# A change to a kernel

A Trainium2 kernel in raw Bass. Each change is traced through the code before it is run; then its result is given, and at the end why.

## The inputs

From the reference program:

~~~python
D_MODEL = 1024
BATCH = 1
SEQ = 512
DEPTH = 2
CHUNK = 64
EPS = 1e-6
ROPE_THETA = 10000.0
MASK_VALUE = -1e30
A_HEADS = 8
A_KV_HEADS = 2
A_HEAD_DIM = 64
A_WIDTH = A_HEADS * A_HEAD_DIM
A_KV_WIDTH = A_KV_HEADS * A_HEAD_DIM
WINDOW = 128
WINDOW_CHUNKS = WINDOW // CHUNK
B_GROUPS = 8
B_GROUP_DIM = 64
B_WIDTH = B_GROUPS * B_GROUP_DIM
B_BLOCK = 128
C_HEADS = 4
C_KEY_DIM = 128
C_VAL_DIM = 128
C_WIDTH = C_HEADS * C_KEY_DIM
N_BRANCH = 3
BRANCH_WIDTH = 512
IN_SIZES = (A_WIDTH, A_KV_WIDTH, A_KV_WIDTH, A_WIDTH,
            B_WIDTH, B_WIDTH, B_WIDTH,
            C_WIDTH, C_WIDTH, C_WIDTH, C_WIDTH,
            N_BRANCH * D_MODEL)
IN_WIDTH = sum(IN_SIZES)
SPLIT_IDX = tuple(int(i) for i in np.cumsum(IN_SIZES)[:-1])
kernel_name = "hybrid_swa_gmlp_hgrn2_block"
_drawn_inputs = setup_inputs
def setup_inputs(seed: int = 0) -> dict:
    key = jax.random.key(seed)
    ks = jax.random.split(key, 16)
    f32 = jnp.float32
    x = jax.random.normal(ks[0], (BATCH, SEQ, D_MODEL), f32)
    offsets = jax.random.randint(ks[1], (BATCH, 1), 0, 1024, dtype=jnp.int32)
    positions = (offsets + jnp.arange(SEQ, dtype=jnp.int32)[None, :]).astype(jnp.int32)
    w_in = jax.random.normal(ks[2], (DEPTH, D_MODEL, IN_WIDTH), f32) * D_MODEL ** -0.5
    b_merge = jax.random.normal(ks[3], (DEPTH, N_BRANCH, D_MODEL), f32) * 0.1
    w_branch = jax.random.normal(ks[4], (DEPTH, N_BRANCH, BRANCH_WIDTH, D_MODEL), f32) * BRANCH_WIDTH ** -0.5
    w_out = jax.random.normal(ks[5], (DEPTH, D_MODEL, D_MODEL), f32) * (0.5 * D_MODEL ** -0.5)
    norm_g = 1.0 + 0.05 * jax.random.normal(ks[6], (DEPTH, D_MODEL), f32)
    final_g = 1.0 + 0.05 * jax.random.normal(ks[7], (D_MODEL,), f32)
    attn_sinks = 0.5 * jax.random.normal(ks[8], (DEPTH, A_HEADS), f32)
    sp_w = jax.random.normal(ks[9], (DEPTH, B_GROUPS, B_BLOCK, B_BLOCK), f32) * (0.5 * B_BLOCK ** -0.5)
    sp_b = 1.0 + 0.1 * jax.random.normal(ks[10], (DEPTH, B_GROUPS, B_BLOCK), f32)
    sp_ln_g = 1.0 + 0.05 * jax.random.normal(ks[11], (DEPTH, B_WIDTH), f32)
    sp_ln_b = 0.05 * jax.random.normal(ks[12], (DEPTH, B_WIDTH), f32)
    hgrn_lb = jax.random.normal(ks[13], (DEPTH, C_WIDTH), f32)
    hgrn_norm_g = 1.0 + 0.05 * jax.random.normal(ks[14], (DEPTH, C_WIDTH), f32)
    return {"x": x, "positions": positions, "w_in": w_in, "b_merge": b_merge,
            "w_branch": w_branch, "w_out": w_out, "norm_g": norm_g, "final_g": final_g,
            "attn_sinks": attn_sinks, "sp_w": sp_w, "sp_b": sp_b, "sp_ln_g": sp_ln_g,
            "sp_ln_b": sp_ln_b, "hgrn_lb": hgrn_lb, "hgrn_norm_g": hgrn_norm_g}
def setup_inputs(seed=0):
    import zlib
    import numpy as np
    out = dict(_drawn_inputs(seed))
    spreads = {}
    factors = {'b_merge': 5.188,
     'attn_sinks': 62.35,
     'sp_b': 3.819,
     'sp_ln_g': 21.896,
     'sp_ln_b': 22.33,
     'hgrn_norm_g': 5.009}
    for name, (base, spread) in spreads.items():
        noise = np.random.default_rng([zlib.crc32(name.encode()), seed]).standard_normal(out[name].shape)
        drawn = base * np.exp(spread * noise) if base else spread * noise
        out[name] = __import__('jax').numpy.asarray(drawn.astype(out[name].dtype))
    for name, factor in factors.items():
        out[name] = (out[name] * factor).astype(out[name].dtype)
    return out
~~~

## The kernel

This version passes the check below. Parts that the changes do not touch are left out, as marked.

~~~python
from contextlib import ExitStack
import numpy as np
import concourse.bass as bass
from concourse import mybir
DEPTH, T, D = 2, 512, 1024
P = 128
KT = D // P
TB = T // P
A_HEADS, HD = 8, 64
EPS = 1e-6
ROPE_THETA = 10000.0
MASK_VALUE = -1e30
# ... lines 13 to 15 left out
KB = 1024
# ... lines 17 to 51 left out
NJP = 3
WB, RB = 2, 3
def constants():
# ... lines 55 to 65 left out
                masks[i, b * s:(b + 1) * s] = 1
    o = P + MASKS
    freq = np.float32(ROPE_THETA) ** (-np.arange(0, HD, 2, dtype=np.float32) / np.float32(HD))
# ... lines 69 to 75 stand in the diff
    ACT = mybir.ActivationFunctionType
    AX = mybir.AxisListType.X
    SCALE = HD ** -0.5
    NC_ = consts.shape[1]
    ctx = ExitStack()
    with ctx:
# ... lines 82 to 88 left out
        XT = at("xT", [P, KT, T], region(16))
        HH = at("h_hi", [P, KT, T], r_hh := region(16), f32r)
        HL = at("h_lo", [P, KT, T], region(16), f32r)
        r_raw = region(8 * RB)
        RAW = at("w_raw", [P, RB, KT * UC], r_raw)
        WLO = at("w_lo", [P, RB, KT * UC], r_raw, f32r)
        WHI = at("w_hi", [P, WB, KT * UC], region(8 * WB), f32r)
# ... lines 96 to 110 left out
        YH = at("y_hi", [P, KT, T], r_scr, f32r)
        YL = at("y_lo", [P, KT, T], r_scr + 16 * KB, f32r)
        GM = at("merge_gate", [P, 2, 2, T], r_scr + 32 * KB)
        XTOK = at("x_tokens", [P, TB, D], r_scr)
# ... lines 115 to 126 left out
        SS = at("sum_sq", [P, T], base[0] - 2 * KB)
# ... lines 128 to 132 left out
        TP = at("product", [P, 2, T], r_at)
# ... lines 134 to 139 left out
        TT = at("full", [P, 2, T], r_tt := region(4))
        KS = at("k_groups_swapped", [P, T], r_tt + 2 * KB)
        CST = at("consts", [P, NC_], region(NC_ * 4 / KB))
# ... lines 143 to 150 left out
        VL = small[:, 0:96].rearrange("p (l c) -> p l c", l=2)
# ... lines 152 to 155 left out
        MV = small[:, 240:248].rearrange("p (b s) -> p b s", b=4)
# ... lines 157 to 159 left out
        RT = small[:, 254:258]
        XS = at("x_stats", [P, TB, KT // 2, 6], r_tt + 2 * KB)
        MS = small[:, 306:310]
# ... lines 163 to 178 left out
        ID = CST[:, 0:P]
# ... lines 180 to 186 left out
        PJ = [ctx.enter_context(nc.psum_tensor(f"pj{b}", [P, T], f32)) for b in range(NJP)]
        M = [ctx.enter_context(nc.psum_tensor(f"mx{b}", [P, T], f32)) for b in range(5)]
        def sem(name):
            return ctx.enter_context(nc.semaphore(name))
# ... lines 191 to 201 left out
        def lsem(name):
            s = sem(name)
# ... lines 204 to 207 left out
        raw_in = [sem(f"raw_in{b}") for b in range(RB)]
        rawx_in = [sem(f"rawx_in{o}") for o in range(2)]
        w_hi, w_lo, w_lo_vec = sem("w_hi"), sem("w_lo"), sem("w_lo_vec")
        vec_step, act_step = sem("vec_step"), sem("act_step")
# ... lines 212 to 219 left out
        rope_done, k_swapped = lsem("rope_done"), lsem("k_swapped")
# ... lines 221 to 235 left out
        sq_ready, ss_added = sem("sq_ready"), sem("ss_added")
        xg_hi, xg_lo = sem("xg_hi"), sem("xg_lo")
        ss_ready = sem("ss_ready")
        x_in = [sem(f"x_in{j}") for j in range(KT // 2)]
# ... lines 240 to 246 stand in the diff
        p_bounds = sem("p_bounds")
        p_ms, p_root, p_rstd, p_diag = sem("p_ms"), sem("p_root"), sem("p_rstd"), sem("p_diag")
        vecT_done, p_diff, p_exp, p_trig, p_sin = sem("vecT_done"), sem("p_diff"), sem("p_exp"), sem("p_trig"), sem("p_sin")
        fg_in = sem("fg_in")
        o_done, o_sq, o_base, o_gain, o_rstd = (sem(n) for n in ("o_done", "o_sq", "o_base", "o_gain", "o_rstd"))
        xk_done, xk_evac, o_sum, o_root = sem("xk_done"), sem("xk_evac"), sem("o_sum"), sem("o_root")
        o_low, o_high, out_sent = sem("o_low"), sem("o_high"), sem("out_sent")
# ... lines 254 to 262 left out
        def out_bank(j):
            return (M[0:4] + PJ + M[4:])[j]
        def bank_of(n):
            return M[n] if n < 2 else PJ[n % NJP]
# ... lines 267 to 278 left out
        def unit_load(v):
# ... lines 280 to 288 left out
            if kind == "out":
                return (buf, w_out[layer, :, i * UC:(i + 1) * UC].rearrange("(k p) c -> p k c", p=P))
# ... lines 291 to 297 left out
        def rows_of(v, half):
            kn = 4 if UNITS[v % NU][0] == "mix" else KT
            return slice(half * kn // 2, (half + 1) * kn // 2), slice(0, UC)
        def raw_part(v, half):
            k, c = rows_of(v, half)
            return raw_of(v).rearrange("p (k c) -> p k c", c=UC)[:, k, c]
        def hi_part(v, half):
            k, c = rows_of(v, half)
            if v >= LAST_OUT:
                o = v - LAST_OUT
                return WOH[o // 2][:, k, o % 2 * UC:o % 2 * UC + UC]
            return WHI[:, v % WB, :].rearrange("p (k c) -> p k c", c=UC)[:, k, c]
        def lo_part(v, half):
            k, c = rows_of(v, half)
            if v >= LAST_OUT:
                o = v - LAST_OUT
                return WOL[o // 2][:, k, o % 2 * UC:o % 2 * UC + UC]
            return WLO[:, slot(v), :].rearrange("p (k c) -> p k c", c=UC)[:, k, c]
# ... lines 316 to 322 left out
                eng.wait_ge(rawx_in[v - LAST_OUT], 16)
            else:
                eng.wait_ge(raw_in[slot(v)], loads(v))
# ... lines 326 to 350 stand in the diff
                sp.dma_start(LNB[:, :], sp_ln_b[layer].partition_broadcast(P)).then_inc(side_in, 16)
                for g in range(2):
                    sp.dma_start(SPB[g * HD:(g + 1) * HD, :, :],
                                 sp_b[layer].rearrange("(c g) t -> g c t", g=2)[g].partition_broadcast(HD))\
                      .then_inc(side_in, 16)
                sp.dma_start(SK, attn_sinks[layer].partition_broadcast(P)).then_inc(side_in, 16)
            for v in range(RB, DEPTH * NU):
                if v == LAST_OUT:
                    sp.wait_ge(state_ready, counted(1)(state_ready, 2))
                elif v == LAST_OUT + 1:
                    sp.wait_ge(pj_done, NJ + JOBS_TO[UNITS.index(("mix", 9))])
                else:
                    sp.wait_ge(pj_done, jobs_to(max(w for w in range(v) if slot(w) == slot(v))))
                load_weights(sp, v)
                if v % NU == UNITS.index(("ag", 0)):
                    sp.wait_ge(pv_done, counted(v // NU)(pv_done, A_HEADS // 2))
                    sp.dma_start(WT[:, :, :], sp_w[v // NU]).then_inc(wT_in, 16)
                if v == RB + 1:
                    sp.wait_ge(p_trig, 1)
# ... lines 370 to 372 left out
                if v == LAST_OUT - NU // 2:
                    sp.wait_ge(rope_done, counted(1)(rope_done, 5))
                    sp.dma_start(FGB[:, :], final_g.partition_broadcast(P)).then_inc(fg_in, 16)
            for tb in range(TB):
                rows = slice(tb * P, (tb + 1) * P)
                sp.wait_ge(o_low, tb + 1)
                sp.dma_start(out[0, rows, 0:T], OUTL[:, tb, :]).then_inc(out_sent, 16)
                sp.wait_ge(o_high, tb + 1)
                sp.dma_start(out[0, rows, T:D], OUTH[:, tb, :]).then_inc(out_sent, 16)
# ... lines 382 to 396 stand in the diff
            pe.wait_ge(fill_done, 1)
            warm(4)
            pe.wait_ge(cst_in, 16)
# ... lines 400 to 407 stand in the diff
            def program(layer):
                upto = counted(layer)
                def operands(n):
# ... lines 411 to 416 left out
                    if kind == "out":
                        return bank_of(n), wh, wl, YH, YL, KT
                    return bank_of(n), wh, wl, HH, HL, KT
                def claim(n, layer):
                    u, t = JOBS[n]
                    if t == 0 and layer * NU + u == 0:
                        pe.wait_ge(quarter_lo, 1)
                    elif t == 0:
                        pe.wait_ge(w_lo, layer * NU + u + 1)
# ... lines 426 to 432 left out
                def project_both(n, layer):
                    claim(n, layer)
# ... lines 435 to 446 stand in the diff
                        if n == 0:
                            pe.wait_ge(xg_lo, layer * KT + k + 1)
                        else:
                            pe.wait_ge(y_lo, upto(y_lo, k + 1))
                        for t in range(2):
                            bank, wh, wl, ah, al, kn = operands(n + t)
                            c = slice(t * P, (t + 1) * P)
                            last = three(bank[:, :], wh[:, k, c], wl[:, k, c], ah[:, k, :], al[:, k, :],
                                         k == 0, k == KT - 1)
                            if k == KT - 1:
                                last.then_inc(pj_done, 1)
                def project(n, layer):
# ... lines 459 to 462 left out
                    if kind in ("ci", "bv"):
                        for b in range(2):
                            tok = slice((2 * t + b) * P, (2 * t + b + 1) * P)
                            for k in range(KT):
                                last = three(bank[:, b * UC:(b + 1) * UC], ah[:, k, tok], al[:, k, tok],
                                             wh[:, k, :], wl[:, k, :], k == 0, k == KT - 1)
# ... lines 469 to 477 left out
                def transpose_values():
                    evacuated(pe, V_JOB, layer)
                    for tb in range(TB):
# ... lines 481 to 488 stand in the diff
                    for tb in range(TB):
                        q0 = tb * P
# ... lines 491 to 501 left out
                def transpose_probs(j):
                    pe.wait_ge(probs_ready, upto(probs_ready, j + 1))
                    for half in range(2):
                        for tb in range(TB):
                            last = pe.transpose(M[half][:, tb * P:(tb + 1) * P], PR[:, half, tb, :], ID)
# ... lines 507 to 644 left out
                def out_tokens():
                    for j in range(2 * TB):
# ... lines 647 to 650 left out
                        if j % TB == 0:
                            pe.wait_ge(w_lo, LAST_OUT + 2 * half + 2)
                            pe.wait_ge(w_lo_vec, LAST_OUT + 2 * half + 2)
                        def add_y(j, k):
                            rows = slice(j % TB * P, (j % TB + 1) * P)
                            last = three(out_bank(j)[:, :], YH[:, k, rows], YL[:, k, rows], WOH[j // TB][:, k, :],
                                         WOL[j // TB][:, k, :], k == 0, k == KT - 1)
                            if k == KT - 1:
                                last.then_inc(o_done, 1)
                        if j == 0:
                            for k in range(KT):
# ... lines 662 to 664 left out
                        elif j > 1:
                            for k in range(KT):
                                add_y(j, k)
                for n in range(NJ):
                    if n == FIRST[("out", 0)] and layer == DEPTH - 1:
                        out_tokens()
                        break
                    if n in (0, FIRST[("out", 0)]):
# ... lines 673 to 683 stand in the diff
                                             start=True, stop=True)
                        last.then_inc(norm_sum, 1)
                    if n == 0 and layer > 0:
# ... lines 687 to 697 left out
        def _(act):
# ... lines 699 to 703 left out
            act.dma_start(VN[:, :], norm_g.rearrange("l (k p) -> (l k) p", p=P)).then_inc(norm_in, 16)
            act.dma_start(VR[0:48, :], b_merge.rearrange("l n (k p) -> (l n k) p", p=P)).then_inc(vec_in, 16)
            act.dma_start(VR[48:56, :], hgrn_norm_g.rearrange("l (k p) -> (l k) p", p=P)).then_inc(vec_in, 16)
            act.dma_start(VR[56:64, :], hgrn_lb.rearrange("l (k p) -> (l k) p", p=P)).then_inc(vec_in, 16)
            def scaled_hi(k, layer):
                return act.activation(HH[:, k, :], XT[:, k, :], ACT.Copy, scale=VL[:, layer, k:k + 1])
            def split_half(v, half):
                act.activation(hi_part(v, half), raw_part(v, half), ACT.Copy).then_inc(w_hi, 1)
            def split_hi(v):
# ... lines 713 to 716 left out
                    act.wait_ge(pj_done, jobs_to(LAST_OUT - 3))
                elif v >= WB:
                    act.wait_ge(pj_done, jobs_to(v - WB))
# ... lines 720 to 730 stand in the diff
            def quarter(q):
                act.wait_ge(first_in[q], 16)
                k = slice(2 * q, 2 * q + 2)
                buf = raw_of(0).rearrange("p (k c) -> p k c", c=UC)
                out_ = WHI[:, 0, :].rearrange("p (k c) -> p k c", c=UC)
                act.activation(out_[:, k, :], buf[:, k, :], ACT.Copy).then_inc(w_hi if q else quarter_hi, 1)
            first_h(0)
            quarter(0)
            first_h(1)
# ... lines 740 to 760 stand in the diff
            def program(layer):
                upto = counted(layer)
                bm, hng, lb, oml, noml = vectors(layer)
                def evac(n):
# ... lines 765 to 772 left out
                    if kind in ("q", "k"):
                        r = ROPE_JOBS.index(n)
                        if r >= 3:
                            act.wait_ge(rope_done, upto(rope_done, r - 2))
                        for a in range(0, P, HD):
                            b, c = a + HD // 2, a + HD
                            act.activation(QS[a:b, r % 3, :], src[b:c], ACT.Copy)
                            act.activation(QS[b:c, r % 3, :], src[a:b], ACT.Copy)
                        act.activation(QR[:, r % 3, :], src, ACT.Copy).then_inc(done, 1)
                    elif kind == "v":
                        act.activation(VF[:, :], src, ACT.Copy).then_inc(done, 1)
                    else:
                        if kind == "bv" and i == 0 and t == 0:
                            act.wait_ge(scores_done, upto(scores_done, A_HEADS // 2))
                        dst, fn = (VC, ACT.Copy) if kind == "ci" else (GV, ACT.Gelu_apprx_tanh)
                        for b in range(2):
                            tb = 2 * t + b
                            last = act.activation(dst[:, tb, i * UC:(i + 1) * UC], src[:, b * UC:(b + 1) * UC], fn,
                                                  scale=RT[:, tb:tb + 1])
# ... lines 792 to 797 left out
                def swap_keys():
                    act.wait_ge(rope_done, upto(rope_done, 1))
# ... lines 800 to 845 left out
                def block4_exp(p):
                    act.wait_ge(diff_done, upto(diff_done, (LEVELS + 2) * p + 1))
                    act.activation(E[1][:, :], E[0][:, :], ACT.Exp, scale=0.5)
                    act.activation(E[0][:, :], E[0][:, :], ACT.Exp, scale=-0.5).then_inc(decay_ready, 1)
# ... lines 850 to 866 left out
                def head_squares(p):
# ... lines 868 to 874 left out
                    act.activation(HR, HS, ACT.Sqrt, bias=EP, scale=1.0 / P).then_inc(oc_root, 1)
                def ln_rsqrt():
                    act.wait_ge(ln_stats, upto(ln_stats, 1))
                    rsqrt(RL, MV[:, :, 1], 1.0).then_inc(ln_rstd, 1)
                def branch_hi(n):
# ... lines 880 to 883 left out
                    act.activation(BRH[:, BRANCH[kind], ct, :], TT[:, gi % 2, :], ACT.Copy).then_inc(br_hi, 1)
                def y_high(m):
                    act.wait_ge(y_full, upto(y_full, m + 1))
                    act.activation(YH[:, m, :], TT[:, m % 2, :], ACT.Copy).then_inc(y_hi, 1)
                def next_x(m):
# ... lines 889 to 891 left out
                    act.activation(TP[:, m % 2, :], XT[:, m, :], ACT.Square).then_inc(sq_ready, 1)
                    scaled_hi(m, DEPTH - 1).then_inc(xg_hi, 1)
                def first_rstd():
                    act.wait_ge(p_ms, 1)
                    act.activation(MS, MS, ACT.Sqrt, bias=EP, scale=1.0).then_inc(p_root, 1)
                def first_sines():
                    act.wait_ge(fill_done, 1)
                    act.wait_ge(p_half, 1)
                    act.activation(SH[:, :], ANG[:, :], ACT.Sin)
                    act.activation(CH[:, :], TRN[:, :], ACT.Sin, bias=PIH, scale=-1.0).then_inc(p_sin, 1)
# ... lines 902 to 904 left out
                def rstd_row():
                    act.wait_ge(norm_sum, upto(norm_sum, 1))
                    act.activation(RS[:, :], M[4][:, :], ACT.Copy).then_inc(rstd_ready, 1)
                    act.wait_ge(rstd_ready, upto(rstd_ready, 1))
                def token_rstd():
                    act.wait_ge(norm_sum, upto(norm_sum, 1))
                    act.activation(RT, M[3][:, 0:TB], ACT.Ln, bias=EP, scale=1.0 / D)
                    chained(act.activation(RS[:, :], M[4][:, :], ACT.Ln, bias=EP, scale=1.0 / D))
                    act.activation(RT, RT, ACT.Exp, scale=-0.5)
                    act.activation(RS[:, :], RS[:, :], ACT.Exp, scale=-0.5).then_inc(rstd_ready, 1)
                    act.wait_ge(rstd_ready, upto(rstd_ready, 1))
                def out_stats(j):
# ... lines 917 to 920 left out
                    if half == 0:
                        act.activation(SQB[:, tb:tb + 1], SQL[:, tb:tb + 1], ACT.Copy, scale=1.0 / D, bias=EPS)\
# ... lines 923 to 925 left out
                    act.activation(SQH[:, tb:tb + 1], SQH[:, tb:tb + 1], ACT.Sqrt, bias=SQB[:, tb:tb + 1],
                                   scale=1.0 / D).then_inc(o_root, 1)
                    act.wait_ge(o_rstd, tb + 1)
                    act.wait_ge(o_gain, tb + 1)
                    act.activation(OUTL[:, tb, :], OUTL[:, tb, :], ACT.Copy, scale=RO[:, tb:tb + 1]).then_inc(o_low, 1)
                def x_back(j):
                    act.wait_ge(xk_done, j + 1)
                    act.activation(x_tokens(j), M[j % 2][:, :].rearrange("p (c d) -> p c d", d=P), ACT.Copy)\
                       .then_inc(xk_evac, 1)
                phase = {n: [] for n in range(NJ + 4)}
                if layer == DEPTH - 1:
# ... lines 937 to 946 stand in the diff
                phase[V_JOB + 3].append((values,))
                for j in range(4):
# ... lines 949 to 967 left out
                for m in range(KT):
# ... lines 969 to 994 left out
        def _(pool):
            pool.memset(ONE[:, :], 1.0)
            pool.memset(EP, EPS)
            pool.memset(PIH, float(np.pi / 2)).then_inc(fill_done, 1)
            def sub(dst, full, hi):
                return pool.tensor_tensor(out=dst, in0=full, in1=hi.bitcast(f32), op=ALU.subtract)
            def split_lo(v):
                pool.wait_ge(w_hi, 2 * v + 1)
                sub(lo_part(v, 0), raw_part(v, 0), hi_part(v, 0)).then_inc(w_lo, 1)
            split_lo(1)
            pool.wait_ge(pos_in, 16)
            pool.tensor_copy(ANG[:, :], POSI[:, :]).then_inc(p_turns, 1)
            pool.wait_ge(p_turns, 1)
            pool.wait_ge(cst_in, 16)
            pool.tensor_scalar(ANG[:, :], ANG[:, :], FREQ, None, ALU.mult).then_inc(p_turns, 1)
            pool.wait_ge(p_turns, 2)
            pool.tensor_scalar(TRN[:, :], ANG[:, :], float(1.0 / two_pi), magic, ALU.mult, ALU.add).then_inc(p_turns, 1)
            pool.wait_ge(p_turns, 3)
            pool.tensor_scalar(TRN[:, :], TRN[:, :], -magic, None, ALU.add).then_inc(p_turns, 1)
            def program(layer):
                upto = counted(layer)
                def ln_affine():
# ... lines 1017 to 1021 left out
                    pool.tensor_tensor(out=GV[:, :, :], in0=GV[:, :, :], op=ALU.add,
                                       in1=LNB[:, :].unsqueeze(1).to_broadcast([P, TB, T])).then_inc(gv_ready, 1)
                def branch_lo(n):
# ... lines 1025 to 1034 left out
                    sub(BRL[:, BRANCH[kind], ct, :], TT[:, gi % 2, :], BRH[:, BRANCH[kind], ct, :]).then_inc(br_lo, 1)
                def y_low(m):
                    pool.wait_ge(y_hi, upto(y_hi, m + 1))
                    sub(YL[:, m, :], TT[:, m % 2, :], YH[:, m, :]).then_inc(y_lo, 1)
# ... lines 1039 to 1043 left out
                for m in range(KT):
                    phase[FIRST[("mix", 3 * (m // 2) + 2)] + 1 + m % 2].append((y_low, m))
                for n in range(NJ + 4):
                    v = layer * NU + JOBS[n][0] + 1 if n < NJ and JOBS[n][1] == 0 else 0
                    if 1 < v < LAST_OUT:
                        split_lo(v)
                    if layer == DEPTH - 1 and n in (FIRST[("mix", 10)], FIRST[("mix", 11)]):
                        split_lo(LAST_OUT + (n > FIRST[("mix", 10)]))
                    for f, *a in phase[n]:
                        f(*a)
                    if layer == DEPTH - 1 and n in (NJ - 8, NJ - 6):
                        split_lo(LAST_OUT + 2 + (n - NJ + 8) // 2)
# ... lines 1056 to 1058 left out
        def _(dve):
# ... lines 1060 to 1065 left out
            def pchain(ins):
                psteps[0] += 1
                ins.then_inc(pro_step, 1)
                dve.wait_ge(pro_step, psteps[0])
            def angle_rest():
                dve.wait_ge(p_turns, 4)
                for c in (c1, c2, c3):
                    pchain(dve.scalar_tensor_tensor(out=ANG[:, :], in0=TRN[:, :], scalar=-c, in1=ANG[:, :],
                                                    op0=ALU.mult, op1=ALU.add))
# ... lines 1075 to 1089 stand in the diff
                                  op=ALU.subtract).then_inc(w_lo_vec if half else w_lo, 1)
            def split_lo(v):
                split_half(v, 1)
            def quarter(q):
                dve.wait_ge(w_hi if q else quarter_hi, 1)
                k = slice(2 * q, 2 * q + 2)
                raw, hi, lo = (a.rearrange("p (k c) -> p k c", c=UC)[:, k, :]
                               for a in (raw_of(0), WHI[:, 0, :], WLO[:, 0, :]))
                dve.tensor_tensor(out=lo, in0=raw, in1=hi.bitcast(f32), op=ALU.subtract)\
                   .then_inc(w_lo if q else quarter_lo, 1)
            def x_stats(j):
                dve.wait_ge(x_in[j], 16)
                for tb in range(TB):
                    last = dve.bn_stats(XS[:, tb, j, :], XTOK[:, tb, 2 * j * P:2 * (j + 1) * P])
                return last
            dve.wait_ge(normT_done, 1)
            dve.tensor_copy(VL[:, :, 0:8], M[1][:, 0:16].rearrange("p (l c) -> p l c", l=2)).then_inc(p_norm, 1)
# ... lines 1107 to 1109 left out
            for c, cn, r0 in ((8, 24, 0), (32, 4, 48)):
                dve.tensor_copy(VL[:, :, c:c + cn], PJ[2][:, r0:r0 + 2 * cn].rearrange("p (l c) -> p l c", l=2))
            dve.tensor_copy(LBT[:, 24:32], PJ[2][:, 56:64]).then_inc(p_vec, 1)
# ... lines 1113 to 1136 stand in the diff
            dve.tensor_tensor(out=LBT[:, 4:8], in0=L0, in1=mx, op=ALU.subtract)
            dve.tensor_tensor(out=LBT[:, 8:12], in0=L1, in1=mx, op=ALU.subtract).then_inc(p_diff, 1)
            def trig():
                dve.wait_ge(p_sin, 1)
                pchain(dve.tensor_tensor(out=SIN[:, :], in0=SH[:, :], in1=CH[:, :], op=ALU.mult))
                pchain(dve.tensor_scalar(SIN[:, :], SIN[:, :], SIGN2, None, ALU.mult))
# ... lines 1143 to 1148 stand in the diff
                dve.wait_ge(p_rstd, 1)
                dve.tensor_tensor(out=DG[:, :, :], in0=ID.unsqueeze(1).to_broadcast([P, TB, P]),
                                  in1=RT.unsqueeze(2).to_broadcast([P, TB, P]), op=ALU.mult).then_inc(p_diag, 1)
            def bounds():
                dve.wait_ge(p_exp, 1)
                e0, e1, sm, p0, p1 = (LBT[:, c:c + 4] for c in (12, 16, 32, 36, 40))
                pchain(dve.tensor_tensor(out=sm, in0=e0, in1=e1, op=ALU.add))
                pchain(dve.reciprocal(sm, sm))
                pchain(dve.tensor_tensor(out=p0, in0=e0, in1=sm, op=ALU.mult))
                pchain(dve.tensor_tensor(out=p1, in0=e1, in1=sm, op=ALU.mult))
                pchain(dve.tensor_tensor(out=p1, in0=p0, in1=p1, op=ALU.add))
                pchain(dve.tensor_tensor(out=VL[:, 0, 36:40], in0=p0, in1=p0, op=ALU.subtract))
                pchain(dve.tensor_tensor(out=VL[:, 1, 36:40], in0=p1, in1=p0, op=ALU.subtract))
                pchain(dve.tensor_scalar(VL[:, :, 36:40], VL[:, :, 36:40], 0.0, 1.0, ALU.max, ALU.min))
                pchain(dve.tensor_scalar(VL[:, :, 40:44], VL[:, :, 36:40], -1.0, 1.0, ALU.mult, ALU.add))
                dve.tensor_scalar(VL[:, :, 44:48], VL[:, :, 40:44], -1.0, None, ALU.mult).then_inc(p_bounds, 1)
                dve.wait_ge(p_bounds, 1)
            def program(layer):
                upto = counted(layer)
                bm, hng, lb, oml, noml = vectors(layer)
                def evac(n):
# ... lines 1170 to 1178 left out
                    elif n in SG_JOBS:
# ... lines 1180 to 1182 left out
                        else:
                            dve.wait_ge(rope_done, upto(rope_done, 5))
# ... lines 1185 to 1190 left out
                    elif kind == "mix":
# ... lines 1192 to 1205 left out
                        add = dve.tensor_tensor(out=TT[:, t, :], in0=TT[:, t, :], in1=TP[:, t, :], op=ALU.add)
                        if b == 2:
                            add.then_inc(y_full, 1)
                        else:
                            chained(add)
                    else:
                        m = 2 * i + t
                        dve.tensor_tensor(out=XT[:, m, :], in0=src, in1=XT[:, m, :], op=ALU.add).then_inc(vec_evac, 1)
                def rope(r):
                    evacuated(dve, ROPE_JOBS[r], layer)
                    if r >= 1:
                        dve.wait_ge(rope_done, upto(rope_done, r))
# ... lines 1218 to 1223 left out
                    dve.tensor_tensor(out=dst, in0=R1[:, :], in1=RS[:, :], op=ALU.mult).then_inc(rope_done, 1)
# ... lines 1225 to 1274 left out
                def block4_diffs(p):
                    if p == 0:
                        dve.wait_ge(rope_done, upto(rope_done, 5))
# ... lines 1278 to 1282 left out
                    dve.scalar_tensor_tensor(out=E[0][:, :].rearrange("p (b u) -> p b u", u=4), in0=b, scalar=2.0,
                                             in1=mid2.unsqueeze(2).to_broadcast([P, 2 * T // 4, 4]),
                                             op0=ALU.mult, op1=ALU.subtract).then_inc(diff_done, 1)
# ... lines 1286 to 1294 left out
                def diffs(p, lev):
# ... lines 1296 to 1301 left out
                    dve.tensor_tensor(out=e[:, :, 1, :], in0=b[:, :, 1, :], in1=mid, op=ALU.subtract).then_inc(diff_done, 1)
# ... lines 1303 to 1313 left out
                def take_block4(p):
                    dve.wait_ge(lev_done, upto(lev_done, (LEVELS + 1) * p + 1))
                    if p == 0:
                        dve.wait_ge(rope_done, upto(rope_done, 5))
# ... lines 1318 to 1448 left out
                def next_x(m):
# ... lines 1450 to 1453 left out
                    else:
                        dve.wait_ge(ss_added, m)
                        add = dve.tensor_tensor(out=SS[:, :], in0=SS[:, :], in1=TP[:, m % 2, :], op=ALU.add)
                        add.then_inc(ss_ready if m == KT - 1 else ss_added, 1)
                    scaled_lo(m, DEPTH - 1, (layer + 1) * KT + m + 1).then_inc(xg_lo, 1)
# ... lines 1459 to 1461 left out
                def out_scaled(j):
# ... lines 1463 to 1466 left out
                    dve.tensor_tensor(out=dst.rearrange("p (c d) -> p c d", d=P),
                                      in0=out_bank(j)[:, :].rearrange("p (c d) -> p c d", d=P), in1=x_tokens(j),
                                      op=ALU.add).then_inc(o_sum, 1)
# ... lines 1470 to 1476 left out
                    dve.wait_ge(o_rstd, tb + 1)
                    dve.scalar_tensor_tensor(out=dst, in0=dst, scalar=RO[:, tb:tb + 1],
# ... lines 1479 to 1486 stand in the diff
                phase[6].append((sinks,))
                phase[V_JOB + (4 if layer else 5)].append((values_even,))
# ... lines 1489 to 1542 left out
                for n in range(NJ + 4):
                    if layer == DEPTH - 1 and n >= FIRST[("out", 0)]:
# ... lines 1545 to 1547 left out
                        if j in (0, 2):
                            split_lo(LAST_OUT + 2 + j // 2)
# ... lines 1550 to 1554 left out
                    if 1 < v < LAST_OUT and early:
                        split_lo(v)
                    due = 1 < v < LAST_OUT and not early
                    for f, *a in phase[n]:
                        if due and (f in (normalise, bounds, gate_product, diffs)
                                    or f is operands and n == STEPS[1]["second_ops"]):
                            split_lo(v)
                            due = False
                        f(*a)
                    if due:
                        split_lo(v)
                    if layer == DEPTH - 1 and n in (FIRST[("mix", 10)] + 1, FIRST[("mix", 11)]):
                        split_lo(LAST_OUT + (n > FIRST[("mix", 10)] + 1))
# ... lines 1568 to 1571 left out
_INS = ["x", "positions", "w_in", "b_merge", "w_branch", "w_out", "norm_g", "final_g", "attn_sinks", "sp_w",
        "sp_b", "sp_ln_g", "sp_ln_b", "hgrn_lb", "hgrn_norm_g"]
def kernel(**inputs):
    import numpy as _np
    import concourse.bacc as _bacc
    from concourse import mybir as _mybir
    from concourse.bass_utils import run_bass_kernel_spmd as _run
# ... lines 1579 to 1584 stand in the diff
    o = nc.dram_tensor("out_0", (1, T, D), _mybir.dt.float32, kind="ExternalOutput").ap()
    build(nc, out=o, **args)
    return _run(nc, [arrays], core_ids=[0]).results[0]["out_0"]
~~~

## The check

Each version is built for the chip and then run in the instruction-level simulator with its race detector on. The run must end, and the outputs must be finite and agree with the reference within bounds. A version can fail by a data race, a semaphore race, a deadlock, NaN or inf, wrong values, a read of memory that it has not written, or a refusal by the build. The simulator fills memory that was never written with NaN and refuses most reads of bytes that still belong to an earlier tile.

## Change 1, to the kernel above

~~~diff
--- before.py
+++ after.py
@@ -69,7 +69,7 @@
     c[:, o] = np.tile(freq, P // (HD // 2))
     c[:, o + 1] = np.where(np.arange(P) % HD < HD // 2, -2.0, 2.0)
     return c
-def build(nc, x, positions, w_in, b_merge, w_branch, w_out, norm_g, final_g, attn_sinks, sp_w, sp_b,
+def build(nc, x, xT, positions, w_in, b_merge, w_branch, w_out, norm_g, final_g, attn_sinks, sp_w, sp_b,
           sp_ln_g, sp_ln_b, hgrn_lb, hgrn_norm_g, consts, out):
     f32, f32r, i32 = mybir.dt.float32, mybir.dt.float32r, mybir.dt.int32
     ALU = mybir.AluOpType
@@ -240,7 +240,8 @@
         norm_in, vec_in, cst_in, pos_in = sem("norm_in"), sem("vec_in"), sem("cst_in"), sem("pos_in")
         first_in = [sem(f"first_in{q}") for q in range(2)]
         quarter_hi, quarter_lo = sem("quarter_hi"), sem("quarter_lo")
-        fill_done, xT_done, xT_evac = sem("fill_done"), sem("xT_done"), sem("xT_evac")
+        fill_done = sem("fill_done")
+        xT_in = [sem(f"xT_in{k}") for k in range(KT)]
         pro_step = sem("pro_step")
         p_half, p_turns = sem("p_half"), sem("p_turns")
         normT_done, p_norm, p_vec = sem("normT_done"), sem("p_norm"), sem("p_vec")
@@ -326,25 +327,30 @@
         def x_tokens(j):
             half, tb = divmod(j, TB)
             return XT[:, 4 * half:4 * half + 4, tb * P:(tb + 1) * P]
-        def x_bank(k):
-            return (M[2:] + PJ)[k % 6]
         block = ctx.enter_context(nc.Block())
         @block.sync
         def _(sp):
             def load_x(j):
                 c = slice(2 * j * P, 2 * (j + 1) * P)
                 sp.dma_start(XTOK[:, :, c], x[0, :, c].rearrange("(b p) d -> p b d", p=P)).then_inc(x_in[j], 16)
+            def load_xT(k):
+                sp.dma_start(XT[:, k, :], xT[k * P:(k + 1) * P, :]).then_inc(xT_in[k], 16)
             buf, src = unit_load(0)
             sp.dma_start(CST[:, :], consts[:, :]).then_inc(cst_in, 16)
-            load_x(0)
+            load_xT(0)
             sp.dma_start(buf[:, 0:2, :], src[:, 0:2, :]).then_inc(first_in[0], 16)
-            load_x(1)
+            load_xT(1)
+            load_xT(2)
             sp.dma_start(buf[:, 2:4, :], src[:, 2:4, :]).then_inc(first_in[1], 16)
-            load_x(2)
+            load_xT(3)
+            load_xT(4)
             sp.dma_start(buf[:, 4:8, :], src[:, 4:8, :]).then_inc(raw_in[0], 16)
-            load_x(3)
+            for k in range(5, KT):
+                load_xT(k)
             load_weights(sp, 1)
             sp.dma_start(POSI[:, :], positions[0].partition_broadcast(P)).then_inc(pos_in, 16)
+            for j in range(KT // 2):
+                load_x(j)
             load_weights(sp, 2)
             def side(layer):
                 sp.dma_start(LNG[:, :], sp_ln_g[layer].partition_broadcast(P)).then_inc(side_in, 16)
@@ -382,15 +388,6 @@
             sp.wait_ge(out_sent, 16 * 2 * TB)
         @block.tensor
         def _(pe):
-            def transpose_x(k):
-                if k % 2 == 0:
-                    pe.wait_ge(x_in[k // 2], 16)
-                if k >= 6:
-                    pe.wait_ge(xT_evac, k - 5)
-                    pe.wait_ge(xg_lo, k - 5)
-                for tb in range(TB):
-                    last = pe.transpose(x_bank(k)[:, tb * P:(tb + 1) * P], XTOK[:, tb, k * P:(k + 1) * P], ID)
-                last.then_inc(xT_done, 1)
             def warm(count):
                 for _ in range(count):
                     pe.matmul(M[0][:, 0:P], ONE[:, :], ONE[:, :], start=True, stop=True)
@@ -400,8 +397,6 @@
             pe.wait_ge(norm_in, 16)
             pe.transpose(M[1][:, 0:16], VN[0:16, :], CST[0:16, 0:16]).then_inc(normT_done, 1)
             warm(5)
-            transpose_x(0)
-            transpose_x(1)
             pe.wait_ge(vec_in, 16 * 3)
             pe.transpose(PJ[2][:, 0:64], VR[0:64, :], CST[0:64, 0:64]).then_inc(vecT_done, 1)
             pe.wait_ge(p_norm, 1)
@@ -435,12 +430,8 @@
                     claim(n + 1, layer)
                     for k in range(KT):
                         if n == 0 and layer == 0:
-                            if k in (1, 2, 3):
-                                if k == 2:
-                                    pe.wait_ge(p_vec, 1)
-                                transpose_x(2 * k)
-                                transpose_x(2 * k + 1)
                             if k == KT // 4:
+                                pe.wait_ge(p_vec, 1)
                                 pe.wait_ge(w_lo, 1)
                             if k == KT // 2:
                                 pe.wait_ge(w_lo_vec, 1)
@@ -481,8 +472,8 @@
                         last = pe.transpose(M[2][:, tb * P:(tb + 1) * P], VF[:, tb * P:(tb + 1) * P], ID)
                     last.then_inc(vT_done, 1)
                 def scores(j):
+                    pe.wait_ge(rope_done, upto(rope_done, j + 2))
                     if j == 0:
-                        pe.wait_ge(rope_done, upto(rope_done, 5))
                         pe.wait_ge(k_swapped, upto(k_swapped, 1))
                     else:
                         pe.wait_ge(pT_evac, upto(pT_evac, j))
@@ -673,11 +664,7 @@
                         project_both(n, layer)
                     elif n not in (1, FIRST[("out", 0)] + 1):
                         project(n, layer)
-                    if n == 1 and layer == 0:
-                        pe.wait_ge(xT_evac, 5)
-                    if n == 2 and layer == 0:
-                        pe.wait_ge(xT_evac, KT)
-                        pe.wait_ge(fill_done, 1)
+                    if n == 3 and layer == 0:
                         pe.wait_ge(p_diag, 1)
                         for tb in range(TB):
                             last = pe.matmul(M[4][:, tb * P:(tb + 1) * P], ONE[:, :], DG[:, tb, :],
@@ -720,11 +707,8 @@
                 for half in range(2):
                     split_half(v, half)
             def first_h(k):
-                act.wait_ge(xT_done, k + 1)
-                act.activation(HH[:, k, :], x_bank(k)[:, :], ACT.Copy, scale=VL[:, 0, k:k + 1]).then_inc(xg_hi, 1)
-            def x_evac(k):
-                act.wait_ge(xg_lo, k + 1)
-                act.activation(XT[:, k, :], x_bank(k)[:, :], ACT.Copy).then_inc(xT_evac, 1)
+                act.wait_ge(xT_in[k], 16)
+                scaled_hi(k, 0).then_inc(xg_hi, 1)
             act.wait_ge(fill_done, 1)
             act.activation(RO[:, 0:1], EP, ACT.Copy)
             act.wait_ge(p_norm, 1)
@@ -740,21 +724,13 @@
             first_h(2)
             quarter(1)
             first_h(3)
-            x_evac(0)
-            x_evac(1)
+            first_h(4)
             weights_in(act, 0)
             split_half(0, 1)
-            first_h(4)
             first_h(5)
             first_h(6)
             first_h(7)
             split_hi(1)
-            x_evac(5)
-            x_evac(2)
-            x_evac(3)
-            x_evac(4)
-            x_evac(6)
-            x_evac(7)
             def rsqrt(dst, src, scale):
                 chained(act.activation(dst, src, ACT.Ln, bias=EP, scale=scale))
                 return act.activation(dst, dst, ACT.Exp, scale=-0.5)
@@ -937,10 +913,10 @@
                     for j in range(2 * TB):
                         phase[X_BACK + 3 * j + 1].append((x_back, j))
                 if layer == 0:
-                    phase[0].append((first_rstd,))
-                    phase[2].append((rstd_row,))
+                    phase[1].append((first_rstd,))
                     phase[2].append((bounds_exp,))
                     phase[2].append((first_sines,))
+                    phase[3].append((rstd_row,))
                 else:
                     phase[1].append((token_rstd,))
                 phase[4].append((swap_keys,))
@@ -1075,15 +1051,12 @@
                 pchain(dve.tensor_scalar(ANG[:, :], ANG[:, :], 0.5, None, ALU.mult))
                 dve.scalar_tensor_tensor(out=TRN[:, :], in0=ANG[:, :], scalar=-1.0, in1=ANG[:, :],
                                          op0=ALU.mult, op1=ALU.max).then_inc(p_half, 1)
-            def first_low(k):
-                dve.wait_ge(xg_hi, k + 1)
-                dve.scalar_tensor_tensor(out=HL[:, k, :], in0=x_bank(k)[:, :], scalar=VL[:, 0, k:k + 1],
-                                         in1=HH[:, k, :].bitcast(f32), op0=ALU.mult, op1=ALU.subtract)\
-                   .then_inc(xg_lo, 1)
             def scaled_lo(k, layer, value):
                 dve.wait_ge(xg_hi, value)
                 return dve.scalar_tensor_tensor(out=HL[:, k, :], in0=XT[:, k, :], scalar=VL[:, layer, k:k + 1],
                                                 in1=HH[:, k, :].bitcast(f32), op0=ALU.mult, op1=ALU.subtract)
+            def first_low(k):
+                scaled_lo(k, 0, k + 1).then_inc(xg_lo, 1)
             def split_half(v, half):
                 dve.wait_ge(w_hi, 2 * v + 1 + half)
                 dve.tensor_tensor(out=lo_part(v, half), in0=raw_part(v, half), in1=hi_part(v, half).bitcast(f32),
@@ -1113,24 +1086,15 @@
             first_low(0)
             quarter(0)
             first_low(1)
-            x_stats(0)
             first_low(2)
             quarter(1)
             first_low(3)
-            x_stats(1)
+            first_low(4)
             split_half(0, 1)
-            first_low(4)
             first_low(5)
-            x_stats(2)
             first_low(6)
             first_low(7)
             split_lo(1)
-            pchain(x_stats(3))
-            for tb in range(TB):
-                last = dve.bn_aggr(MV[:, tb, :], XS[:, tb, :, :])
-            pchain(last)
-            pchain(dve.tensor_tensor(out=MS, in0=MV[:, :, 0], in1=MV[:, :, 0], op=ALU.mult))
-            dve.tensor_tensor(out=MS, in0=MS, in1=MV[:, :, 1], op=ALU.add).then_inc(p_ms, 1)
             dve.wait_ge(p_vec, 1)
             L0, L1, mx = LBT[:, 24:28], LBT[:, 28:32], LBT[:, 0:4]
             pchain(dve.tensor_tensor(out=mx, in0=L0, in1=L1, op=ALU.max))
@@ -1143,6 +1107,15 @@
                 pchain(dve.tensor_tensor(out=COS[:, :], in0=SH[:, :], in1=SH[:, :], op=ALU.mult))
                 dve.tensor_scalar(COS[:, :], COS[:, :], -2.0, 1.0, ALU.mult, ALU.add).then_inc(p_trig, 1)
                 dve.wait_ge(p_trig, 1)
+            def statistics():
+                for j in range(KT // 2):
+                    last = x_stats(j)
+                pchain(last)
+                for tb in range(TB):
+                    last = dve.bn_aggr(MV[:, tb, :], XS[:, tb, :, :])
+                pchain(last)
+                pchain(dve.tensor_tensor(out=MS, in0=MV[:, :, 0], in1=MV[:, :, 0], op=ALU.mult))
+                dve.tensor_tensor(out=MS, in0=MS, in1=MV[:, :, 1], op=ALU.add).then_inc(p_ms, 1)
             def rstd_diagonal():
                 dve.wait_ge(p_root, 1)
                 dve.reciprocal(RT, MS).then_inc(p_rstd, 1)
@@ -1479,8 +1452,9 @@
                                              in1=FGB[:, T:D], op0=ALU.mult, op1=ALU.mult).then_inc(o_high, 1)
                 phase = {n: [] for n in range(NJ + 4)}
                 if layer == 0:
-                    phase[0].append((rstd_diagonal,))
+                    phase[0].append((statistics,))
                     phase[0].append((angle_rest,))
+                    phase[1].append((rstd_diagonal,))
                     phase[2].append((trig,))
                 for r, n in enumerate(ROPE_AT if layer else ROPE_FIRST):
                     phase[n].append((rope, r))
@@ -1579,6 +1553,7 @@
     nc = _bacc.Bacc("TRN2", target_bir_lowering=False, num_devices=1)
     arrays = {f"in_{n}": _np.ascontiguousarray(inputs[n]) for n in _INS}
     arrays["in_consts"] = constants()
+    arrays["in_xT"] = _np.ascontiguousarray(arrays["in_x"][0].T)
     arrays["in_sp_w"] = _np.ascontiguousarray(_np.transpose(arrays["in_sp_w"], (0, 3, 1, 2)))
     args = {n[3:]: nc.dram_tensor(n, a.shape, _mybir.dt.from_np(a.dtype), kind="ExternalInput").ap()
             for n, a in arrays.items()}
~~~

### Trace

1. Hunks in order.
- `build` gains the argument `xT`.
- Semaphores `xT_done` and `xT_evac` go; eight `xT_in[k]` come.
- `x_bank` goes. SP loads `XT[:, k, :]` directly from `xT`, and the `XTOK` loads move behind `POSI`.
- PE loses `transpose_x` (banks M[2..4], PJ). The `p_vec` wait moves to k = 2.
- `scores(j)` waits `rope_done` j + 2 for each j, where j = 0 used to wait 5.
- The `norm_sum` matmuls into M[4] move from n = 2 to n = 3; the `xT_evac` and `fill_done` waits go.
- ACT: `first_h` reads XT and `x_evac` goes. `first_rstd` moves from phase 0 to 1, `rstd_row` from 2 to 3.
- DVE: `first_low` goes through `scaled_lo`. The statistics move into phase 0 and `rstd_diagonal` into phase 1.
- Host: `in_xT` is built.

2. New input. `arrays["in_x"][0].T` has shape (1024, 512). The argument name is `n[3:]` = `xT`, which matches the signature. `xT[k * P:(k + 1) * P, :]` is [128, 512] and `XT[:, k, :]` is [128, 512], both f32, partition in dim 0, contiguous rows. For k = 7 the rows are 896 to 1023, in bounds. The queue is SP and neither dtype nor transpose is involved, so the DMA is legal.

3. Who orders XT before its readers? `xT_in[k]` receives one increment of 16 from one DMA, and `first_h(k)` waits 16. The Trainium skill's DMA page says only the full 16 shows that all data landed, and that in-flight transfers need separate semaphores; each k has its own. DVE's `scaled_lo(k, 0, k + 1)` waits `xg_hi` k + 1, incremented by ACT after its wait on `xT_in[k]`. For k = 0, 3 and 7 the values are 1, 4 and 8. ACT issues `first_h` in order 0 to 7, so the counts match. The chain from DMA through ACT to DVE is closed.

4. Later writers of XT. The "out" evacuation on DVE adds into `XT[:, m, :]`. DVE has already waited for `xg_hi` 8, which covers ACT's layer 0 reads and, through them, the DMA writes. The removed `x_evac` no longer needs a replacement order.

5. Does PE start-up still run? `warm` writes M[0]; norm goes to M[1]; the vector transpose goes to PJ[2]. PE waits `p_norm` before the projection writes M[1]. At n = 0, k = 2 it waits `p_vec`. DVE increments `p_vec` before `first_low(0)`, and that needs `vecT_done`, which PE has issued before the loop. Job 2 is the first to write PJ[2], after that wait. No cycle and no bank conflict.

6. The k loop. k = 0 waits `xg_lo` 1 and `quarter_lo`; k = 2 `w_lo` 1; k = 4 `w_lo_vec` 1; k = 7 `xg_lo` 8. DVE order is low 0, quarter 0, low 1, low 2, quarter 1, low 3, low 4, `split_half(0, 1)`, low 5 to 7. ACT order is h0, quarter 0, h1, h2, quarter 1, h3, h4, half 1, h5 to h7. Nothing in either waits for PE progress any more; formerly bank reuse did. `split_half(0, 1)` on DVE waits `w_hi` 2: quarter 1 gives 1, ACT's half 1 gives 2. It closes.

7. Could `statistics` deadlock? It waits `x_in[j]` 16, and SP issues those four loads without any wait before them. `p_ms` is incremented in DVE phase 0. ACT's `first_rstd` in phase 1 gives `p_root`; DVE's `rstd_diagonal` in phase 1 gives `p_diag`; PE after job 3 waits `p_diag`; ACT's `rstd_row` in phase 3 waits `norm_sum`. PE reaches job 3 through PJ[2] and PJ[0], both free, and through unit 1's weights, split by `split_lo(1)` before the programs. ACT's phase 2 needs `p_diff` (prologue) and `p_half` (`angle_rest`, DVE phase 0); DVE's `trig` needs `p_sin`, from ACT phase 2. No engine waits for its own later work.

8. Same-engine reads inside `statistics`. `pchain(last)` follows the last `bn_stats`, another the last `bn_aggr`, another the square; the last sum increments `p_ms`, which ACT waits on. The VectorE page warns that a dependent read without a semaphore is stale; every dependent pair here has a wait. `pro_step` is incremented only by DVE and `psteps` counts in program order.

9. XS sits at `r_tt + 2 * KB`, as does KS. ACT's `swap_keys` writes KS only after `rope_done` 1, and `rope(0)` follows `statistics` on DVE. TT shares the bytes too and is written much later. Closed.

10. XTOK sits at `r_scr`, bytes 0 to 16 KiB, and its last reads are now later: DVE phase 0. Could ACT's evacuation of job 0 or 1 overwrite it first? `x_stats(3)` already stood after `first_low(7)` and `split_lo(1)`, and job 0's projection needed neither `x_stats(3)` nor `p_ms`. What changes is that `first_rstd` no longer stands in ACT phase 0. The addresses of QS, QR and VF are left out. The printed sharers of `r_scr` are YH, YL and GM, all merge data. SH and CH, if they lie there, are written after `p_half`, behind `statistics`. No printed line makes an overlap.

11. RS and RT. RT is written under `p_rstd` before `p_diag`, then PE, then `norm_sum`, then `rstd_row`; ACT's later `scale=RT` reads come behind that. M[4] is read by `rstd_row` in ACT phase 3; whether `rope` waits on `rstd_ready` is left out. `ONE` is covered: PE waits `fill_done` at its start.

12. `scores(j)`: is j + 2 enough? `swap_keys` uses `rope_done` 1 for keys, so rope 0 is k and ropes 1 to 4 are the four q jobs. Pair j needs rope j + 1, that is `rope_done` j + 2: 2, 3, 4, 5. For j = 3 it is 5, as before. `k_swapped` remains at j = 0.

13. Did the old wait on 5 protect something else? Job 0's and 1's banks M[0] and M[1] are evacuated by ACT before job 2, whose evacuation precedes `rope(1)`. The buffers that softmax writes, and whether they share bytes with QS, QR or R1, are left out, as are the banks of `scores`. The DVE and SP places that rely on all five ropes carry their own `rope_done` 5 waits (`block4_diffs`, `take_block4`, the evacuation, FGB). The new wait is never stronger, so it adds no deadlock.

14. Weighing. Values are the same transposed input, so numerics are unchanged. The riskiest new access is DVE's read of the DMA-written XT, closed by `act.wait_ge(xT_in[k], 16)` and `xg_hi`. What remains is a possible race through unprinted aliases, from the earlier start of `scores` or the later XTOK reads; no printed line shows one. The forecast is a pass.

Verdict before the run: it passes the check (chance of passing: 66 in 100).

### Result

The version failed with a semaphore race.

~~~text
SemaphoreRace: Pool (I-7624) increments semaphore 106:w_lo from 1 to 2 and is not ordered after PE (I-400)'s wait for it >= 1, which can be met by DVE (I-7933) (incremented it to 1) and also by this update: on hardware the wait may pass after either.
~~~

## Trying a fix

Pool (I-7624) is `split_lo(1)`, which raises `w_lo` from 1 to 2. PE (I-400) is the k = 2 wait for 1, meant for DVE's (I-7933) `quarter(1)`. Pool waits only for `w_hi` 3, which ACT's `split_hi(1)` supplies without waiting for that DVE update. Formerly ACT's `first_h(6)` and `first_h(7)` stood before `split_hi(1)` and waited for `xT_done`, whose last transposes PE issued at k = 3, after its `w_lo` wait. Replacing `xT_done` by `xT_in` removed that order. With PE's wait and the counts left as they are, Pool's update must follow either PE's wait or DVE's counted update. A Pool wait for `w_lo` 1 supplies the latter and ties ACT to no PE progress. `w_lo_vec` needs no mending: DVE alone makes its updates, in program order.

~~~diff
--- before.py
+++ after.py
@@ -978,4 +978,5 @@
                 pool.wait_ge(w_hi, 2 * v + 1)
                 sub(lo_part(v, 0), raw_part(v, 0), hi_part(v, 0)).then_inc(w_lo, 1)
+            pool.wait_ge(w_lo, 1)
             split_lo(1)
             pool.wait_ge(pos_in, 16)
~~~

Only DVE's `quarter(1)` can meet the new wait, since Pool has not yet updated `w_lo`. Pool's update then follows the one PE counted, and all totals stay the same. No cycle arises: `quarter(1)` needs `xT_in`, ACT's quarters and `p_norm`, while Pool has already given `fill_done`. The remaining risk is a second fault hidden by the first, likely in unprinted aliases of `XTOK` or in the earlier `scores`. That keeps the forecast of a pass moderate. Chance of passing: 70 in 100.

The patched version passed the check.

The pass confirms that ordering Pool's update behind DVE's closes the race, and no second fault showed; the patched version was not run on a chip. The patch cures the fault, since DVE's `quarter(1)` must now finish before Pool can raise `w_lo`. It gives up any overlap of Pool's `split_lo(1)`, and of the Pool angle work behind it, with a late `quarter(1)`. Every line of the change stays.

## Why change 1 failed

The deciding rule concerns waits for at least a count. An increment that the wait did not count is safe when it is ordered after the wait, or after the increments that the wait counted. Before the change the first held, through `xT_done`. The patch supplies the second.

A chip could be harmed too. In the failing version no printed wait orders Pool behind DVE's quarter 1, so Pool's increment could release PE before the low part of k = 2 is written; k = 3 also waits `xg_lo` 4, which DVE raises behind quarter 1. WLO shares `r_raw` with RAW, so PE would multiply raw weights at k = 2. That needs DVE to lag; not run.

The trace in hindsight. Step 6 went wrong. It lists "k = 2 `w_lo` 1" and even records "Nothing in either waits for PE progress any more; formerly bank reuse did", then closes on deadlock alone. It assumed that reaching 1 means DVE's quarter 1, without listing the incrementers of `w_lo`. Two printed lines show them: `.then_inc(w_lo if q else quarter_lo, 1)` on DVE and `.then_inc(w_lo, 1)` in Pool's `split_lo`.

Bank reuse was also the wrong name for the lost order: it made PE wait for ACT and DVE (`xT_evac`, `xg_lo`). What made ACT wait for PE was `xT_done` k + 1 in each `first_h`. Step 7 mentions `split_lo(1)` but only as a source of weights.

Step 10's "What changes is that `first_rstd` no longer stands" is incomplete: `x_stats(0)` to `x_stats(2)` also move, from among the `first_low` calls into phase 0. Step 1's "The `p_vec` wait moves to k = 2" is false, without effect here: it already stood at k = 2. Step 14 leaves only "a possible race through unprinted aliases", while this race stood in printed lines. The patched version's pass shows no race from such aliases.

To carry over. When a change removes a producer's handshake on one engine, take each semaphore that several engines or DMAs increment and check that every increment past a waited value is still ordered after that wait, or after the increments that the wait counts. An order that ran through the removed waits counts as lost until another chain is found.
